# A change to a kernel

A Trainium2 kernel in raw Bass. Each change is traced through the code before it is run; then its result is given, and at the end why.

## The inputs

From the reference program:

~~~python
D_MODEL = 1024
BATCH = 1
SEQ = 256
DEPTH = 1
D_MIX = D_MODEL
GLA_HEADS = 4
GLA_DV = (D_MIX // 2) // GLA_HEADS
GLA_DK = GLA_DV // 2
GLA_LOWRANK = 16
GLA_TAU = 16.0
GLA_CHUNK = 16
ATT_HEADS = 8
ATT_HD = (D_MIX - GLA_HEADS * GLA_DV) // ATT_HEADS
DILATIONS = ((128, 1), (512, 4), (2048, 16))
ATT_BLOCK = 128
N_GROUPS = 4
EXPERTS_PER_GROUP = 8
N_EXPERTS = N_GROUPS * EXPERTS_PER_GROUP
TOP_K = 2
D_FF_EXPERT = 512
MOE_BLOCK = 128
EPS = 1e-6
GLA_QK = GLA_HEADS * GLA_DK
GLA_V = GLA_HEADS * GLA_DV
ATT_W = ATT_HEADS * ATT_HD
IN_SIZES = (GLA_QK, GLA_QK, GLA_V, GLA_V, GLA_LOWRANK, ATT_W, ATT_W, ATT_W)
IN_SPLITS = tuple(sum(IN_SIZES[:i + 1]) for i in range(len(IN_SIZES) - 1))
IN_COLS = sum(IN_SIZES)
CTX_LEN = 256
GRID_W = 64
CHUNK = 64
HG_DK = 128
HG_HEADS = D_MODEL // HG_DK
HG_DV = D_MODEL // HG_HEADS
HG_FDIM = HG_HEADS * HG_DK
HG_VDIM = HG_HEADS * HG_DV
ML_HEADS = 4
ML_DV = D_MODEL // ML_HEADS
ML_DK = ML_DV // 2
ML_QKDIM = ML_HEADS * ML_DK
def setup_inputs(seed=0):
    out = dict(first_inputs(seed))
    for name, value in second_inputs(seed + 1).items():
        if name != "x":
            out[name + "_2"] = value
    return out
def setup_inputs(seed=0):
    import zlib
    import numpy as np
    out = dict(_drawn_inputs(seed))
    spreads = {}
    factors = {'router_group_b': 6.566,
     'router_expert_b': 3.429,
     'ctx_2': 2.771,
     'b_ada_2': 2.693,
     'norm1_g_2': 8.0,
     'norm2_g_2': 11.787,
     'hg_lb_logits_2': 6.852,
     'hg_norm_g_2': 8.0,
     'ml_conv_b_2': 64.0,
     'ml_norm_g_2': 44.694,
     'b_group_2': 20.003,
     'b_router_2': 46.504,
     'final_norm_g_2': 7.995,
     'ml_conv_w_2': 6.702}
    for name, (base, spread) in spreads.items():
        noise = np.random.default_rng([zlib.crc32(name.encode()), seed]).standard_normal(out[name].shape)
        drawn = base * np.exp(spread * noise) if base else spread * noise
        out[name] = jnp.asarray(drawn.astype(out[name].dtype))
    for name, factor in factors.items():
        out[name] = (out[name] * factor).astype(out[name].dtype)
    return out
~~~

## The kernel

This version passes the check below. Parts that the changes do not touch are left out, as marked.

~~~python
from contextlib import ExitStack, contextmanager
import concourse.bass as bass
from concourse import mybir
ALU = mybir.AluOpType
ACT = mybir.ActivationFunctionType
AX_X = mybir.AxisListType.X
F32 = mybir.dt.float32
I32 = mybir.dt.int32
U8 = mybir.dt.uint8
P = 128
D = 1024
T = 256
TT = T // P
# ... lines 14 to 18 left out
AH, AHD = 8, 64
# ... lines 20 to 23 left out
NE, NG, EPG = 32, 4, 8
FF = 512
KF = FF // P
SLOTS = 32
# ... lines 28 to 30 left out
        self.sem, self.n = sem, 0
# ... lines 32 to 43 left out
        def sem(name):
            sems.append(nc.alloc_semaphore(tag + name))
            return sems[-1]
# ... lines 47 to 55 left out
    c.h = sb("residual", [P, TT, D])
    c.ident = sb("ident", [P, P])
    c.ones = sb("ones", [P, P])
# ... lines 59 to 69 left out
    c.ps = stack.enter_context(nc.psum_tensor("ps", [P, 8, BANK], F32))
    c.vch = Chain(stack.enter_context(nc.semaphore("vector_steps")))
# ... lines 72 to 82 left out
    c.S = c.states[:, 0:2 * D].rearrange("p (d n) -> p d n", d=2)
# ... lines 84 to 114 left out
def piece(c, slot, n=FF, k=KD):
# ... lines 116 to 118 left out
    slot = 3 * u + which
    if which == 2:
        src = W[2][0, e].rearrange("o (p k) f -> p o (k f)", k=KF)
    else:
        src = W[which][0, e].rearrange("o (p k) f -> p o (k f)", k=KD)
# ... lines 124 to 130 left out
def keep_busy(c, pe, bank, n):
    for _ in range(n):
        pe.matmul(c.ps[:, bank, 0:P], c.ident[:], c.ident[:], start=True, stop=True, skip_group_check=True)
# ... lines 134 to 136 left out
def mixer1(c, t, mod):
    nc, ps, h = c.nc, c.ps, c.h
    with phase(nc, "m1_") as (st, sb, sem):
# ... lines 140 to 165 left out
        AT = sb("AT", [P, GH, 4, P])
        cnt, add = (home[x].rearrange("p (t n) -> p t n", t=TT) for x in ("cnt", "add"))
# ... lines 168 to 199 left out
        s_zero, s_ident, s_iota, s_dist, s_AT0 = (sem(x) for x in ("half_made", "ident_made", "iota_made", "dist_made", "AT_zeroed"))
        s_sq, s_stat, s_rstd, s_n = sem("squares"), sem("stat"), sem("rstd"), sem("normed")
# ... lines 202 to 223 left out
        ADA, WO, NX = 6, 6 + NP_, 8 + NP_
# ... lines 225 to 239 left out
        def _(sp):
# ... lines 241 to 253 left out
            W = [t[x] for x in ("expert_w1", "expert_w3", "expert_w2")]
# ... lines 255 to 317 left out
        def _(pe):
# ... lines 319 to 500 left out
            for i2 in range(TT):
                for hd in range(GH):
                    for jt in range(i2 + 1):
                        last = pe.matmul(ps[:, i2, hd * P:(hd + 1) * P], AT[:, hd, jt * 2 + i2, :],
# ... lines 505 to 510 left out
            for tt in range(TT):
                pe.wait_ge(s_cat, tt + 1)
                for k in range(4):
                    last = pe.transpose(ps[:, 2 + tt, k * P:(k + 1) * P], n[:, tt, k * P:(k + 1) * P], c.ident[:])
# ... lines 515 to 655 left out
        def _(dve):
# ... lines 657 to 714 left out
            def weights(it):
# ... lines 716 to 720 left out
                dve.tensor_tensor(s, s, den[:, it, :][:, :, None].to_broadcast([P, AH, w]), ALU.mult).then_inc(s_P, 1)
# ... lines 722 to 739 left out
            def differences(l):
# ... lines 741 to 745 left out
                dve.tensor_tensor(Dl[:, l % 2].rearrange("p c (b e) -> p (c b) e", e=2 * L), g, ref, ALU.subtract).then_inc(s_D, 1)
            def gather_diag(l):
                dve.wait_ge(s_A, l + 1)
                mask = c.mask_d[:] if l == 0 else mask_f[:, min(l, len(LEVELS)) - 1, :]
                for par in range(2):
                    src = ps[:, 2 * (l % 2) + par, :].rearrange("p (hh i n) -> p hh i n", hh=2, i=2)
# ... lines 752 to 796 left out
def context(c, t, sb, sem, nT, sq, wide, kw):
    ps = c.ps
# ... lines 799 to 835 left out
    XW = T + 2
# ... lines 837 to 840 left out
    K = (two(sq[:, 0:512]), two(kwF[:, 2 * XW:2 * XW + 512]))
# ... lines 842 to 855 left out
    s_xt, s_n, s_raw, s_g, s_mv, s_rows = (sem("ctx_" + a) for a in ("x_tr", "nT", "raw", "gates", "moved", "rows_in"))
# ... lines 857 to 860 left out
    def sp_half(sp, v):
        g, second = unit(v)
        a = cols[g - 2]
        sp.dma_start(half[:, second, :].rearrange("p (k n) -> p k n", k=KD // 2),
                     t["w_in_2"][0, second * 512:second * 512 + 512, a:a + 512].rearrange("(k p) n -> p k n", p=P)).then_inc(s_w[second], 16)
        if g in ROWED and not second:
            sp.dma_start(brow2, t["b_in_2"][:, a:a + 512]).then_inc(s_row, 16)
    def sp_step(sp, i):
        for v in range(2, HALVES):
            if STEP[v - 2] + 2 == i:
                g, second = unit(v - 2)
# ... lines 872 to 881 left out
    def pe_transposes(pe):
        for b in range(4):
            for q in range(4):
                k, tt = 2 * b + q // 2, q % 2
                mm = pe.transpose(ps[:, b, q * P:(q + 1) * P], xc[:, tt, k * P:(k + 1) * P], c.ident[:])
            mm.then_inc(s_xt, 1)
    def act_rows(act):
        act.wait_ge(s_gm, 2)
        for b in range(4):
# ... lines 891 to 894 left out
            ins.then_inc(s_n, 1)
    def act_gates(act):
# ... lines 897 to 900 left out
        act.activation(LI, ps[0:MH, 6, :].rearrange("p (d n) -> p d n", d=2), ACT.Copy).then_inc(s_rows, 1)
        act.activation(LF, ps[0:MH, 7, :].rearrange("p (d n) -> p d n", d=2), ACT.Copy).then_inc(s_rows, 1)
    def pe_taken(pe):
        pe.wait_ge(c.s_small, SMALL)
        pe.wait_ge(s_n, 4)
# ... lines 906 to 918 left out
    def pe_early(pe, i, last=False):
        for what, g, r in late if last else early[i]:
# ... lines 921 to 929 left out
            elif what in ("mk_tr", "hf_tr"):
# ... lines 931 to 936 left out
                src = Kc[g] if what == "mk_tr" else K[r]
# ... lines 938 to 961 left out
    def pe_main(pe, i):
# ... lines 963 to 967 left out
        g, second = unit(v)
        kind = units[g][0]
        if v == 0:
            pe.wait_ge(s_rows, 2)
# ... lines 972 to 986 left out
        for b in (6, 7):
            if g in ROWED:
                for k in range(KD // 2):
                    k8 = 4 * second + k
                    mm = pe.matmul(ps[:, b, :], nT[:, k8, (b - 6) * P:(b - 5) * P], w[:, k, :], start=(k8 == 0), stop=(k8 == KD - 1),
                                   skip_group_check=True)
                if not second:
                    mm = pe.matmul(ps[:, b, :], c.ones[0:1, :], brow2, start=False, stop=False, skip_group_check=True)
            else:
                for j in range(2):
                    for k in range(KD // 2):
                        k8, at = 4 * second + k, (2 * (b - 6) + j) * P
                        mm = pe.matmul(ps[:, b, j * T:(j + 1) * T], w[:, k, at:at + P], nT[:, k8, :], start=(k8 == 0 and j == 0), stop=(k8 == KD - 1),
                                       skip_group_check=True)
# ... lines 1001 to 1004 left out
    def act_early(act, i, last=False):
# ... lines 1006 to 1032 left out
    def act_main(act, i):
# ... lines 1034 to 1037 left out
        g, second = unit(at_step[i])
# ... lines 1039 to 1046 left out
        for j in range(2):
# ... lines 1048 to 1055 left out
            else:
                d, h0 = a // 2, 4 * (a % 2) + 2 * j
                for h2 in range(2):
                    src = ps[:, b, h2 * T:(h2 + 1) * T]
# ... lines 1060 to 1063 left out
        link = lambda ins: c.vch(dve, ins)
        link(dve.memset(Vm[:, :, :, MDV:VW], 1.0))
        dve.memset(Xc, 0.0).then_inc(s_pad, 1)
    def dve_step(dve, i):
        link = lambda ins: c.vch(dve, ins)
        rev = lambda v, d: v[:, ::-1] if d else v
        if i == 1:
            dve.wait_ge(s_rows, 2)
# ... lines 1072 to 1076 left out
            dve.tensor_tensor(lbl[:], lbl[:], lbm[:, :, None, :].to_broadcast([P, 2, 2, HH]), ALU.subtract).then_inc(s_lb, 1)
# ... lines 1078 to 1113 left out
        if i in at_step and unit(at_step[i])[1] and units[unit(at_step[i])[0]][0] in ("mk", "hf"):
# ... lines 1115 to 1118 left out
            if kind == "mk":
                for j in range(2):
                    ch = 2 * a + j
                    src, dst = Xc[:, j * XW:j * XW + T + 4], Kc[g][:, j, :]
# ... lines 1123 to 1148 left out
    x.pe_taken, x.act_gates = pe_taken, act_gates
    x.act_rows, x.act_early, x.act_main = act_rows, act_early, act_main
    x.pe_transposes, x.pe_gates, x.pe_moves, x.pe_early, x.pe_main = pe_transposes, pe_gates, pe_moves, pe_early, pe_main
    x.dve_start, x.dve_step = dve_start, dve_step
    return x
def moe(c, t, w, last):
    nc, ps, h = c.nc, c.ps, c.h
    with phase(nc, w["tag"]) as (st, sb, sem):
        NR = NG + NE
        STATIC = NE - 2
        SETS = w["sets"]
        TURNS = STATIC // SETS
        mod, ready = w.get("mod"), w.get("ready")
        gain, shift = c.egain, c.eshift
        if mod is not None:
            gate_m = sb("gate_m", [P, 256])
        if last:
            free = h[:].rearrange("p t d -> p (t d)")
            wide, frow = free[:, 0:D].rearrange("p (v n) -> p v n", v=8), free[:, D:2 * D]
            srow, wrow = (free[:, a:a + 2 * T].rearrange("p (a n) -> p a n", a=2) for a in (0, 2 * T))
            cmp = frow[0:1, 0:(MAXBLK - NE) * NE].rearrange("p (b e) -> p b e", e=NE)
            tri = c.mask_x[:].rearrange("p l n -> p (l n)").bitcast(F32)[:, 0:P]
            more = sb("fifth_down", [P, KD * FF])
        else:
            kw = h[:].rearrange("p t d -> p (t d)").rearrange("p (d t n) -> p d t n", d=2, t=TT)
            frow = c.ctx_w[:, 0, 0:D]
            wide, srow, wrow = sb("wide", [P, 8, P]), sb("srow", [P, 2, T]), sb("wrow", [P, 2, T])
            cmp = c.ctx_big[0:1, 0:(MAXBLK - NE) * NE].rearrange("p (b e) -> p b e", e=NE)
            tri = sb("tri", [P, P])
# ... lines 1178 to 1183 stand in the diff
        n = sb("n", [P, TT, D])
        third = c.three if SETS == 3 else None
        if SETS == 3:
            nT, sq = third[:, 1, 0:KD * T].rearrange("p (k n) -> p k n", k=KD), third[:, 0, 0:D]
# ... lines 1188 to 1193 left out
        gl, el = lg[:, 0, :, 0:NG], lg[:, 1]
        ie = sb("iota_e", [P, NE])
        ip_i = sb("iota_p_i", [P, 1], I32)
        ibx = sb("iota_b", [1, MAXBLK - NE])
        gm = sb("gm", [P, TT])
        gidx = sb("gidx", [P, TT])
        gprob = sb("gprob", [P, TT])
        ghot = sb("ghot", [P, TT, NG])
        gtmp = sb("gtmp", [P, TT, NG])
        ies = sb("iota_fraction", [P, NE])
        top8 = sb("top8", [P, TT, 8])
# ... lines 1205 to 1210 stand in the diff
        cum = sb("cum", [P, NE])
        base = sb("base", [P, NE])
        eid = sb("eid", [1, MAXBLK - NE])
# ... lines 1214 to 1216 left out
        sp_ = sb("slot_of_partition", [P, 1])
        Gt = sb("Gt", [P, TT, SLOTS])
        Gtmp = sb("Gtmp", [P, TT, SLOTS])
        xg = sb("xg", [P, KD, SLOTS])
        xT = sb("xT", [P, KD, SLOTS])
# ... lines 1222 to 1225 left out
        x = context(c, t, sb, sem, nT, sq, wide, kw) if "context" in w else None
        s_frow, s_frt, s_fr, s_gm = sem("final_row_in"), sem("final_row_spread"), sem("final_row_ready"), sem("gate_in")
        s_first, s_uph, s_tot = [sem(f"first_half_in{j}") for j in range(2)], sem("half_up_done"), sem("totals_done")
        s_sq, s_stat, s_rstd, s_n = sem("squares"), sem("stat"), sem("rstd"), sem("normed")
# ... lines 1230 to 1235 stand in the diff
        s_half = [sem(f"second_half_in{j}") for j in range(4)]
        downs = [c.ring[:, 2, :], c.ring[:, 5, :]] + ([third[:, 2, :]] if SETS == 3 else []) + [c.states[:, 0:KD * FF]]
        downs.append(more[:])
        ROW_AT, ROW_IN = (5, 4) if last else (STATIC - 1, STATIC - 2)
# ... lines 1240 to 1246 stand in the diff
        s_up, s_gather, s_comb, s_xm, s_down = (sem(x) for x in (
            "up_done", "gather_done", "combine_done", "x_scaled", "down_done"))
        s_silu, s_xg, s_y = sem("silu_done"), sem("x_transposed"), sem("y_taken")
        s_g, s_gT, s_Gt, s_xT, s_Gw = (sem(x) for x in ("g_ready", "gT_ready", "Gt_ready", "xT_ready", "Gw_ready"))
# ... lines 1251 to 1253 left out
        VO = 5 if x is None else 6
        W = [t[w[x]] for x in ("w1", "w3", "w2")]
        acc = lambda tt, a, b: ps[:, a:b, tt * 256:(tt + 1) * 256]
        def count(eng):
            eng.wait_ge(s_table, 1)
            return eng.value_load(npair_i[0:1, 0:1], min_val=1, max_val=(MAXBLK - STATIC) // 2)
        block = st.enter_context(nc.Block())
        @block.sync
        def _(sp):
# ... lines 1263 to 1266 left out
            def load_expert(i):
                u, e, done = i % SETS, bass.ds(i, 1), i - SETS + 1
# ... lines 1269 to 1279 left out
                if i in DOWN_AFTER:
                    later = DOWN_AFTER[i]
                    sp.wait_ge(s_down, max(j for j in range(later) if down_at(j) == down_at(later)) + 1)
# ... lines 1283 to 1285 left out
            if mod is not None:
                for m in range(4):
                    at = 5 * D + m * 256
                    sp.dma_start(gate_m[32 * m:32 * m + 32, :], row_view(mod, at, at + 256, 32)).then_inc(s_gm, 16)
# ... lines 1290 to 1293 left out
            def load_last(u, e, done):
# ... lines 1295 to 1300 left out
                sp.wait_ge(s_down, done)
                load_one(c, sp, sems, u, 2, W, e)
            pairs = count(sp)
# ... lines 1304 to 1316 left out
            else:
                sp.wait_ge(s_up, 2 * pairs + STATIC)
                for p in (0, 1, 3):
                    m2_load(c, sp, t, p)
                sp.wait_ge(s_down, 2 * pairs + STATIC)
                m2_load(c, sp, t, 2)
        @block.gpsimd
        def _(pool):
            link = lambda ins: c.pch(pool, ins)
            pool.iota(ie[:], [[1, NE]], base=0, channel_multiplier=0, allow_small_or_imprecise_dtypes=True).then_inc(s_ie, 1)
            pool.wait_ge(s_ie, 1)
            pool.tensor_scalar(ies[:], ie[:], 1.0 / 1024, None, ALU.mult).then_inc(s_ie, 1)
            link(pool.iota(ibx[:], [[1, MAXBLK - NE]], base=0, channel_multiplier=0, allow_small_or_imprecise_dtypes=True))
            link(pool.iota(ip_i[:], [[0, 1]], base=0, channel_multiplier=1))
            link(pool.memset(tri[:], 1.0))
            pool.affine_select(out=tri[:], in_=tri[:], compare_op=ALU.is_gt, fill=0.0, base=0,
                               pattern=[[1, P]], channel_multiplier=-1).then_inc(s_iota, 1)
            if x is not None:
                x.pool_start(pool)
            if last:
# ... lines 1337 to 1343 left out
            pool.wait_ge(s_out, 2)
            link(pool.tensor_scalar(stat[:, 0, 2:4], stat[:, 0, 2:4], 1.0 / D, None, ALU.mult))
            link(pool.tensor_tensor(stat[:, 1, 2:4], stat[:, 1, 2:4], stat[:, 0, 2:4], ALU.add))
# ... lines 1347 to 1369 stand in the diff
                        mm = pe.matmul(ps[32 * j:32 * j + 32, 5, 0:256], Gt[:, tt, :], n[:, tt, j * 256:(j + 1) * 256],
                                       start=(tt == 0), stop=(tt == TT - 1))
                mm.then_inc(s_gather, 1)
            def combine():
                for tt in range(TT):
                    for m in range(4):
                        r = slice(32 * m, 32 * m + 32)
# ... lines 1377 to 1386 stand in the diff
                known = isinstance(i, int)
                down = down_at(i) if known else u
                w2 = downs[down].rearrange("p (k f) -> p k f", k=KF)
                pe.wait_ge(s_xT, i + 1)
                pe.wait_ge(s_g, i + 1)
                for k in range(KD):
                    if known and k == 0:
                        pe.wait_ge(s_w1[u], 16 * q + 16)
                        pe.wait_ge(s_w3[u], 16 * q + 16)
                        if i == SETS:
                            pe.wait_ge(s_first[0], 16)
                            pe.wait_ge(s_first[1], 16)
                    elif looped and k == 0:
                        pe.wait_ge(s_w1[u], 16 * q + (16 * (LOOPED // SETS) + 16))
                        pe.wait_ge(s_w3[u], 16 * q + (16 * (LOOPED // SETS) + 16))
                    elif not known and not looped and k % 4 == 0:
# ... lines 1403 to 1408 left out
                    for j in range(4):
                        mm = pe.matmul(ps[32 * j:32 * j + 32, 4, 0:256].rearrange("p (w f) -> p w f", w=2),
                                       xT[:, k, :], w13[:, :, k, j * P:(j + 1) * P],
# ... lines 1412 to 1430 stand in the diff
                pe.wait_ge(s_gT, i + 1)
                pe.wait_ge(s_xg, i + 2)
                if looped:
                    pe.wait_ge(s_w2[down], 16 * q + 16 * down_nth(LOOPED + u))
                else:
                    pe.wait_ge(s_w2[down], 16 * down_nth(i) if known else 16 * q + (16 * down_uses(u) + 16))
                for j in range(KF):
                    for m in range(4):
# ... lines 1439 to 1449 stand in the diff
                    x.pe_moves(pe)
                    x.pe_main(pe, i)
                if known and i == ROW_AT:
                    pe.wait_ge(s_rows, 1)
                    pe.wait_ge(s_rtk, 2)
                    if x is not None:
                        x.pe_ended(pe)
                    pe.wait_ge(s_frow, 16)
                    for half in range(2):
                        pe.matmul(ps[:, 6 + half, :], c.ones[0:1, :], frow[0:1, 512 * half:512 * half + 512], start=True, stop=True).then_inc(s_frt, 1)
            for i in range(STATIC if x is not None else LOOPED):
                expert(i, i // SETS, i % SETS)
            if x is None:
                with pe.Fori(0, (STATIC - LOOPED) // SETS) as q:
                    for u in range(SETS):
                        expert(SETS * q + (LOOPED + u), q, u, True)
            pairs = count(pe)
# ... lines 1467 to 1473 stand in the diff
                keep_busy(c, pe, 5, 26)
        @block.scalar
        def _(act):
            for tt in range(TT):
                act.activation(n[:, tt, :], h[:, tt, :], ACT.Copy, scale=c.hsq[:, tt:tt + 1]).then_inc(s_n, 1)
            act.wait_ge(s_gd, 1)
            act.activation(gtmp[:], gtmp[:], ACT.Exp).then_inc(s_ge, 1)
            if x is not None:
                x.act_rows(act)
            act.wait_ge(s_vd, 1)
            act.activation(gate[:, 1, :], gate[:, 0, :], ACT.Exp).then_inc(s_ve, 1)
            gated = ACT.Silu if x is None else ACT.Sigmoid
            act.activation(act_g[:], c.ones[:], gated).then_inc(s_y, 1)
            def expert(i):
                known = isinstance(i, int)
                act.wait_ge(s_up, i + 1)
                act.wait_ge(s_g, i + 1)
                act.wait_ge(s_y, i + 1)
                act.activation(act_g[:], ps[:, 4, 0:P], gated).then_inc(s_silu, 1)
                if x is not None and known:
                    x.act_early(act, i)
                def take_y():
                    act.wait_ge(s_down, i + 1)
                    act.wait_ge(s_comb, i + 1)
                    act.activation(y[:], ps[:, 5, 0:256], ACT.Copy).then_inc(s_y, 1)
                second = known and i == 1
                if x is not None and second:
# ... lines 1501 to 1515 left out
            pairs = count(act)
# ... lines 1517 to 1519 left out
            act.wait_ge(s_comb, 2 * pairs + (STATIC + 1))
# ... lines 1521 to 1534 left out
        def _(dve):
            link = lambda ins: c.vch(dve, ins)
            by_k = lambda v: v[:, 1, :, None].to_broadcast([P, KD, SLOTS])
            def take_x(j):
                dve.wait_ge(s_gather, j + 1)
                dve.transpose(xg[:], ps[:, 5, 0:256].rearrange("p (s k) -> p k s", k=KD)).then_inc(s_xg, 1)
                dve.wait_ge(s_xg, j + 1)
                if mod is None:
                    dve.tensor_tensor(xT[:], xg[:], by_k(gain), ALU.mult).then_inc(s_xT, 1)
                else:
                    dve.tensor_tensor(xT[:], xg[:], by_k(gain), ALU.mult).then_inc(s_xm, 1)
                    dve.wait_ge(s_xm, j + 1)
                    dve.tensor_tensor(xT[:], xT[:], by_k(shift), ALU.add).then_inc(s_xT, 1)
# ... lines 1548 to 1557 left out
            wide_of = lambda x, m: x[:, :, None].to_broadcast([P, TT, m])
            row_of = lambda x, m: x[:, None, 0:m].to_broadcast([P, TT, m])
            def below(dst, vals, bound, m):
                for tt in range(TT):
                    ins = dve.scalar_tensor_tensor(dst[:, tt, :], vals[:, tt, :], bound(tt), ies[:, 0:m], ALU.is_lt, ALU.add)
                return ins
            def at_index(dst, idx, base):
                for tt in range(TT):
# ... lines 1566 to 1645 stand in the diff
                    x.dve_start(dve)
                dve.tensor_copy(srow[:], ps[:, 6, :].rearrange("p (a n) -> p a n", a=2)).then_inc(s_rtk, 1)
                dve.tensor_copy(wrow[:], ps[:, 7, :].rearrange("p (a n) -> p a n", a=2)).then_inc(s_rtk, 1)
                dve.wait_ge(s_rtk, 2)
            def block_table():
                link(dve.tensor_tensor(cmp[:], ibx[0:1, :, None].to_broadcast([1, MAXBLK - NE, NE]),
                                       cum[0:1, None, :].to_broadcast([1, MAXBLK - NE, NE]), ALU.is_ge))
                link(dve.tensor_reduce(eid[:], cmp[:], AX_X, ALU.add))
                link(dve.tensor_scalar(eid_i[:, NE:], eid[:], float(NE - 1), None, ALU.min))
                link(dve.tensor_copy(eid_i[:, 0:NE], ie[0:1, :]))
                link(dve.tensor_scalar(npair[:], cum[0:1, NE - 1:NE], float(NE + 1 - STATIC), None, ALU.add))
                link(dve.tensor_copy(npair_i[:], npair[:]))
                dve.tensor_scalar(npair_i[:], npair_i[:], 1, None, ALU.logical_shift_right).then_inc(s_table, 1)
            def expert(i):
                def step(j, ins):
                    ins.then_inc(s_vo, 1)
                    dve.wait_ge(s_vo, i * VO + j)
                dve.wait_ge(s_silu, i + 1)
                if x is not None:
                    step(1, dve.tensor_tensor(act_g[:], act_g[:], ps[:, 4, 0:P], ALU.mult))
                spread = lambda v: v.rearrange("p (s k) -> p k s", k=KF)
                dve.tensor_tensor(g[:], spread(act_g[:]), spread(ps[:, 4, P:2 * P]), ALU.mult).then_inc(s_g, 1)
                dve.wait_ge(s_g, i + 2)
                if not isinstance(i, int) or i:
                    dve.wait_ge(s_down, i)
# ... lines 1671 to 1692 stand in the diff
                if isinstance(i, int) and i == 4:
                    block_table()
                if mod is not None:
                    dve.wait_ge(s_down, i + 1)
                    dve.tensor_tensor(y[:], ps[:, 5, 0:256], gate_m[:], ALU.mult).then_inc(s_y, 1)
            if mod is not None:
                dve.wait_ge(s_gm, 64)
            for i in range(STATIC):
                expert(i)
            pairs = count(dve)
            with dve.Fori(0, pairs) as q:
                for u in range(2):
                    expert(2 * q + (STATIC + u))
            dve.wait_ge(s_comb, 2 * pairs + (STATIC + 1))
            by_m = lambda ap: ap.rearrange("p (m n) -> p m n", m=4)
            if not last:
                dve.wait_ge(s_fr, 2)
                for m in range(4):
# ... lines 1711 to 1713 left out
                    dve.tensor_tensor(h[:, :, cs], ps[:, m, :].rearrange("p (t n) -> p t n", t=TT),
                                      frow[:, None, cs].to_broadcast([P, TT, 256]), ALU.mult).then_inc(s_end, 1)
# ... lines 1716 to 1723 left out
            link(dve.tensor_reduce(stat[:, 0, 0:TT], part[:], AX_X, ALU.add))
# ... lines 1725 to 1744 left out
def mixer2(c, t, mod):
    nc, ps, h = c.nc, c.ps, c.h
    with phase(nc, "m2_") as (st, sb, sem):
# ... lines 1748 to 1752 left out
        S, C, mctx, lb, oml = c.S, c.C, c.mctx, c.lb, c.oml
# ... lines 1754 to 1762 left out
        F = FT[:, 0:4096].rearrange("p (d a n) -> p d a n", d=2, a=HH)
        tot = FT[:, 4128:4128 + 2048]
        K = s4.rearrange("p (d a n) -> p d a n", d=2, a=HH)
        AT = s5.rearrange("p (a q n) -> p a q n", a=HH, q=4)
# ... lines 1767 to 1772 left out
        gate = s4[:, 0:2 * D].rearrange("p (t n) -> p t n", t=TT)
# ... lines 1774 to 1776 left out
        X = FT[:, 0:8 * PADW].rearrange("p (a n) -> p a n", a=8)
        QK = FT[:, 2080:4128].rearrange("p (a n) -> p a n", a=8)
# ... lines 1779 to 1784 left out
        gate_m = Qb[:, 0:2 * D].rearrange("p (t n) -> p t n", t=TT)
# ... lines 1786 to 1814 left out
        tri = sb("tri", [P, 2, P])
# ... lines 1816 to 1823 left out
        s_gm, s_n, s_n1, s_hsc, s_tr, s_nTa, s_nTd, s_nTp = (sem(a) for a in (
# ... lines 1825 to 1829 left out
        s_ys, s_yr, s_silu, s_y, s_ytr, s_ya = (sem(a) for a in ("y_stat", "y_rstd", "hg_gate", "y_ready", "y_tr", "yaT"))
        s_pick = sem("ml_pick")
        s_pad, s_g, s_raw, s_mv, s_rows, s_az, s_ln, s_max, s_ex, s_cols, s_ctk = (sem("ml_" + a) for a in (
            "padded", "gates", "raw", "moved", "rows_in", "az", "ln", "max", "exps", "cols", "cols_taken"))
        s_x, s_xtk, s_cv, s_qk, s_v, s_vtk, s_gate = (sem("ml_" + a) for a in ("qk", "qk_taken", "conv", "qk_silu", "tok", "tok_taken", "gate"))
# ... lines 1835 to 1877 left out
        def _(sp):
# ... lines 1879 to 1881 left out
            W = [t[x] for x in ("w_gate_2", "w_up_2", "w_down_2")]
# ... lines 1883 to 1899 left out
        def _(pool):
# ... lines 1901 to 1938 left out
            pool.wait_ge(s_y, 2)
# ... lines 1940 to 1956 left out
            pool.memset(rw[:, :, NG:NE], 0.0).then_inc(s_rpad, 1)
            pool.memset(rb[:, NG:NE], 0.0).then_inc(s_rpad, 1)
            pool.dma_start(rw[:, :, NE:RW], t["w_router_2"][0].rearrange("(k p) e -> p k e", p=P)).then_inc(s_rw, 16)
            pool.dma_start(rw[:, :, 0:NG], t["w_group_2"][0].rearrange("(k p) e -> p k e", p=P)).then_inc(s_rw, 16)
            pool.dma_start(rb[:, 0:NG], row_view(t["b_group_2"], 0, NG)).then_inc(s_rb, 16)
            pool.dma_start(rb[:, NE:RW], row_view(t["b_router_2"], 0, NE)).then_inc(s_rb, 16)
            pool.tensor_tensor(halves, c.ident[:, 0:RW], c.ident[:, RW:P], ALU.add).then_inc(s_rpad, 1)
            pool.wait_ge(c.s_gain, 3 * GAIN)
            pool.tensor_copy(shw, c.eshift[:, 0, :][:, :, None].to_broadcast([P, KD, P])).then_inc(s_shw, 1)
# ... lines 1966 to 1968 left out
            pool.dma_start(g1, row_view(mod, 2 * D, 3 * D)).then_inc(s_g1, 16)
# ... lines 1970 to 1974 left out
            pool.tensor_tensor(rw, rw, c.egain[:, 0, :][:, :, None].to_broadcast([P, KD, RW]), ALU.mult).then_inc(s_rwg, 1)
# ... lines 1976 to 1983 left out
        def _(pe):
            for tt in range(TT):
                pe.wait_ge((s_n, s_n1)[tt], 1)
# ... lines 1987 to 2085 left out
            pe.wait_ge(s_rows, 2)
# ... lines 2087 to 2111 left out
            pe.wait_ge(s_y, 2)
# ... lines 2113 to 2208 left out
            def router(ks, tokens):
                for k in ks:
                    j = k % 2
                    mm = pe.matmul(ps[RW * j:RW * j + RW, 4, tokens], rw[:, k, :], hT[:, k, tokens], start=(k < 2), stop=(k >= KD - 2),
                                   skip_group_check=True)
# ... lines 2214 to 2237 left out
        def _(act):
# ... lines 2239 to 2320 left out
            def take_filler(f):
                i, j = divmod(f, 4)
                act.wait_ge(s_fl, f + 1)
                src = ps[:, 2 + f % 2, 0:T]
# ... lines 2325 to 2716 left out
    mod = nc.dram_tensor("modulation_rows", (2, 6 * 1024), _mybir.dt.from_np(_np.dtype("float32"))).ap()
# ... lines 2718 to 2720 left out
~~~

## The check

Each version is built for the chip and then run in the instruction-level simulator with its race detector on. The run must end, and the outputs must be finite and agree with the reference within bounds. A version can fail by a data race, a semaphore race, a deadlock, NaN or inf, wrong values, a read of memory that it has not written, or a refusal by the build. The simulator fills memory that was never written with NaN and refuses most reads of bytes that still belong to an earlier tile.

## Change 1, to the kernel above

~~~diff
--- before.py
+++ after.py
@@ -1178,6 +1178,7 @@
             more = sb("fourth_down", [P, KD * FF])
         route = sb("routing", [P, 2 * T])
         Gw2, GwT = route[:, 0:T], route[:, T:2 * T]
+        pos_ps, pos0_ps, tot_ps = ps[:, 7, 256:256 + 2 * NE], ps[:, 7, 384:384 + TT], ps[:, 6, 256:256 + NE]
         by_expert = lambda a, b: route[:, a * NE:b * NE].rearrange("p (t e) -> p t e", e=NE)
         em, pos, etmp, both = by_expert(0, 2), by_expert(6, 8), by_expert(12, 14), by_expert(14, 16)
         hot, lg = (route[:, a * NE:(a + 4) * NE].rearrange("p (x t e) -> p x t e", x=2, t=TT) for a in (2, 8))
@@ -1205,6 +1206,7 @@
         topi = sb("topi", [P, TT])
         gate = sb("gate", [P, 2, TT])
         slot = sb("slot", [P, 2, TT])
+        hot0, pos0 = slot[:, 0, :], gate[:, 1, :]
         over = etmp
         nblk = sb("nblk", [P, NE])
         nblk_i = sb("nblk_i", [P, NE], I32)
@@ -1230,6 +1232,7 @@
         s_tr, s_nTa, s_nTd, s_lg, s_lgtk = sem("tr"), sem("nT_even"), sem("nT_odd"), sem("lg_done"), sem("lg_taken")
         s_gd, s_ge, s_vd, s_ve, s_iota, s_ie = (sem(x) for x in ("gdiff", "gexp", "vdiff", "vexp", "iota", "iota_experts"))
         s_hot, s_pos, s_slot, s_rows, s_rtk = (sem(x) for x in ("hot", "pos_done", "slots", "rows_done", "rows_taken"))
+        s_hot0, s_pos0 = sem("first_hot"), sem("first_pos_done")
         s_table = sem("block_table")
         sems = w["sems"]
         s_w1, s_w3, s_w2 = sems[0:3 * SETS:3], sems[1:3 * SETS:3], sems[2:3 * SETS:3] + sems[3 * SETS:]
@@ -1240,7 +1243,8 @@
         AGAIN = (0, 1, 3) if SETS == 2 else (2, 0, 1)
         down_at = lambda i: i if i < len(downs) else AGAIN[(i - len(downs)) % len(AGAIN)]
         DOWN_AFTER = {2: 4, 3: 5, 5: 6, 6: 7, 7: 8, 8: 9, 9: 10} if SETS == 2 else {}
-        DOWN_AFTER.update((i, i) for i in range(11 if SETS == 2 else 5, STATIC))
+        DOWN_AFTER.update(((i, i) for i in range(11, STATIC)) if SETS == 2 else
+                          ((i, {3: 6, 5: 5}.get(i, i + 1)) for i in range(3, STATIC - 1) if i != 4))
         LOOPED = 6
         down_nth = lambda i: sum(down_at(j) == down_at(i) for j in range(i + 1))
         down_uses = lambda u: sum(down_at(j) == u for j in range(STATIC))
@@ -1347,23 +1351,23 @@
             link(pool.tensor_tensor(c.hsq[:], stat[:, 1, 2:4], c.neg_half[:, 0:TT], ALU.pow))
         @block.tensor
         def _(pe):
-            def residual():
-                for m in range(4):
+            def residual(ms=range(4)):
+                for m in ms:
                     mm = pe.matmul(ps[:, m, :].rearrange("p (t n) -> p t n", t=TT), c.ident[:], h[:, :, m * 256:(m + 1) * 256],
                               start=True, stop=False, skip_group_check=True)
-                mm.then_inc(s_comb, 1)
-            if x is not None:
-                x.pe_transposes(pe)
-                keep_busy(c, pe, 7, 11)
-            else:
-                residual()
-                keep_busy(c, pe, 7, 4)
-            pe.wait_ge(s_hot, 1)
-            pe.wait_ge(s_iota, 1)
-            pe.matmul(ps[:, 4, 0:2 * NE], tri[:], both[:].rearrange("p t e -> p (t e)"), start=True, stop=False, skip_group_check=True)
-            pe.matmul(ps[:, 4, NE:2 * NE], c.ones[:], both[:, 0, :], start=False, stop=True, skip_group_check=True).then_inc(s_pos, 1)
-            pe.matmul(ps[:, 6, 0:NE], c.ones[:], both[:, 0, :], start=True, stop=False, skip_group_check=True)
-            pe.matmul(ps[:, 6, 0:NE], c.ones[:], both[:, 1, :], start=False, stop=True, skip_group_check=True).then_inc(s_tot, 1)
+                if ms[-1] == 3:
+                    mm.then_inc(s_comb, 1)
+            def first_positions():
+                pe.wait_ge(s_hot0, 1)
+                pe.wait_ge(s_iota, 1)
+                pe.matmul(pos0_ps, tri[:], hot0, start=True, stop=False, skip_group_check=True)
+                pe.matmul(pos0_ps[:, 1:2], c.ones[:], hot0[:, 0:1], start=False, stop=True, skip_group_check=True).then_inc(s_pos0, 1)
+            def positions():
+                pe.wait_ge(s_hot, 1)
+                pe.matmul(pos_ps, tri[:], both[:].rearrange("p t e -> p (t e)"), start=True, stop=False, skip_group_check=True)
+                pe.matmul(pos_ps[:, NE:2 * NE], c.ones[:], both[:, 0, :], start=False, stop=True, skip_group_check=True).then_inc(s_pos, 1)
+                pe.matmul(tot_ps, c.ones[:], both[:, 0, :], start=True, stop=False, skip_group_check=True)
+                pe.matmul(tot_ps, c.ones[:], both[:, 1, :], start=False, stop=True, skip_group_check=True).then_inc(s_tot, 1)
             def gather():
                 for tt in range(TT):
                     for j in range(4):
@@ -1377,10 +1381,24 @@
                         mm = pe.matmul(ps[:, m, tt * 256:(tt + 1) * 256], GwT[r, tt * P:(tt + 1) * P], y[r, :],
                                        start=False, stop=False, skip_group_check=True)
                 mm.then_inc(s_comb, 1)
+            if x is not None:
+                x.pe_transposes(pe)
+                keep_busy(c, pe, 7, 2)
+            else:
+                residual((0, 1))
+            first_positions()
+            if x is not None:
+                keep_busy(c, pe, 7, 6)
+            else:
+                residual((2,))
             pe.wait_ge(s_n, 2)
             pe.wait_ge(s_Gt, 1)
             gather()
-            keep_busy(c, pe, 7, 4)
+            if x is not None:
+                keep_busy(c, pe, 7, 8)
+            else:
+                residual((3,))
+                keep_busy(c, pe, 7, 3)
             def expert(i, q, u, looped=False):
                 here = c.ring[:, 3 * u:3 * u + 3, :] if u < 2 else third[:]
                 w13 = here[:, 0:2, :].rearrange("p w (k f) -> p w k f", k=KD)
@@ -1412,19 +1430,24 @@
                                        start=(k == 0), stop=(k == KD - 1))
                     if known and i == 0 and k == KD // 2 - 1:
                         mm.then_inc(s_uph, 1)
+                        positions()
                 mm.then_inc(s_up, 1)
                 first, second = known and i == 0, known and i == 1
-                if first:
-                    if x is not None:
-                        x.pe_taken(pe)
-                        residual()
-                elif x is not None and known:
+                if x is not None and second:
+                    x.pe_taken(pe)
+                    residual()
+                if x is not None and known and not first:
                     x.pe_early(pe, i)
                 pe.wait_ge(s_Gt, i + 2)
                 pe.wait_ge(s_y, i + 1)
                 gather()
+                if second:
+                    pe.wait_ge(s_slot, 1)
+                    for v in range(8):
+                        mm = pe.transpose(ps[:, 6 + v // 4, (v % 4) * P:(v % 4 + 1) * P], wide[:, v, :], c.ident[:])
+                    mm.then_inc(s_rows, 1)
                 if not first:
-                    pe.wait_ge(s_Gw, i + 1)
+                    pe.wait_ge(s_Gw, i)
                     combine()
                     if x is not None and known and not second:
                         x.pe_main(pe, i)
@@ -1439,11 +1462,6 @@
                         mm = pe.matmul(ps[32 * m:32 * m + 32, 5, 0:256], gT[:, j, :],
                                        w2[:, j, m * 256:(m + 1) * 256], start=(j == 0), stop=(j == KF - 1))
                 mm.then_inc(s_down, 1)
-                if first:
-                    pe.wait_ge(s_slot, 1)
-                    for v in range(8):
-                        mm = pe.transpose(ps[:, 6 + v // 4, (v % 4) * P:(v % 4 + 1) * P], wide[:, v, :], c.ident[:])
-                    mm.then_inc(s_rows, 1)
                 if x is not None and second:
                     pe.wait_ge(s_rtk, 2)
                     x.pe_gates(pe)
@@ -1467,7 +1485,7 @@
             with pe.Fori(0, pairs) as q:
                 for u in range(2):
                     expert(2 * q + (STATIC + u), q, u)
-            pe.wait_ge(s_Gw, 2 * pairs + (STATIC + 1))
+            pe.wait_ge(s_Gw, 2 * pairs + STATIC)
             pe.wait_ge(s_y, 2 * pairs + (STATIC + 1))
             combine()
             if not last:
@@ -1566,80 +1584,82 @@
                     ins = dve.scalar_tensor_tensor(dst[:, tt, :], ies[:], idx[:, tt:tt + 1], base[:, tt, :], ALU.is_equal, ALU.add)
                 return ins
             link(dve.tensor_reduce(gm[:], gl, AX_X, ALU.max))
+            for tt in range(TT):
+                ins = dve.max(top8[:, tt, :], el[:, tt, 0:EPG])
+            link(ins)
+            link(dve.tensor_tensor(slot[:, 1, :], el[:, :, 0], top8[:, :, 1], ALU.is_ge))
+            link(dve.tensor_tensor(hot0, gl[:, :, 0], gm[:], ALU.is_ge))
+            dve.tensor_tensor(hot0, hot0, slot[:, 1, :], ALU.mult).then_inc(s_hot0, 1)
             link(below(gtmp, gl, lambda tt: gm[:, tt:tt + 1], NG))
             link(dve.tensor_reduce(gidx[:], gtmp[:], AX_X, ALU.min))
+            dve.tensor_tensor(gtmp[:], gl, wide_of(gm, NG), ALU.subtract).then_inc(s_gd, 1)
             for tt in range(TT):
                 ins = dve.tensor_scalar(ghot[:, tt, :], ies[:, 0:NG], gidx[:, tt:tt + 1], -1e30, ALU.not_equal, ALU.mult)
             link(ins)
+            dve.wait_ge(s_pos0, 1)
+            link(dve.tensor_copy(pos0, pos0_ps))
+            for tt in range(TT):
+                ins = dve.tensor_scalar(Gt[:, tt, :], ie[:], pos0[:, tt:tt + 1], hot0[:, tt:tt + 1], ALU.is_equal, ALU.mult)
+            ins.then_inc(s_Gt, 1)
             by_group = lambda v: v[:].rearrange("p t (g e) -> p (t g) e", g=NG)
             link(dve.tensor_tensor(by_group(em), by_group(el), ghot[:].rearrange("p t g -> p (t g)")[:, :, None].to_broadcast([P, TT * NG, EPG]), ALU.add))
             for tt in range(TT):
                 ins = dve.max(top8[:, tt, :], em[:, tt, :])
             link(ins)
+            dve.wait_ge(s_Gt, 1)
+            dve.tensor_tensor(gate[:, 0, :], top8[:, :, 1], top8[:, :, 0], ALU.subtract).then_inc(s_vd, 1)
             below(etmp, em, lambda tt: top8[:, tt, 0:1], NE)
             link(below(pos, em, lambda tt: top8[:, tt, 1:2], NE))
+            take_x(0)
             link(dve.tensor_reduce(topi[:], etmp[:], AX_X, ALU.min))
             dve.tensor_tensor(hot[:, 0], row_of(ies, NE), wide_of(topi, NE), ALU.is_equal)
             link(at_index(em, topi, pos))
             link(dve.tensor_reduce(gidx[:], em[:], AX_X, ALU.min))
             at_index(both, gidx, hot[:, 0]).then_inc(s_hot, 1)
-            dve.tensor_tensor(gtmp[:], gl, wide_of(gm, NG), ALU.subtract).then_inc(s_gd, 1)
             dve.tensor_tensor(hot[:, 1], row_of(ies, NE), wide_of(gidx, NE), ALU.is_equal)
-            dve.tensor_tensor(gate[:, 0, :], top8[:, :, 1], top8[:, :, 0], ALU.subtract).then_inc(s_vd, 1)
-            dve.wait_ge(s_ge, 1)
-            link(dve.tensor_reduce(gprob[:], gtmp[:], AX_X, ALU.add))
             dve.wait_ge(s_iota, 1)
             link(dve.tensor_scalar(ip_i[:], ip_i[:], SLOTS - 1, None, ALU.bitwise_and))
+            def early_one_hot(e):
+                for tt in range(TT):
+                    ins = dve.tensor_scalar(Gt[:, tt, :], ie[:], pos[:, tt, e:e + 1], both[:, tt, e:e + 1], ALU.is_equal, ALU.mult)
+                ins.then_inc(s_Gt, 1)
             dve.wait_ge(s_pos, 1)
-            link(dve.tensor_copy(pos[:], ps[:, 4, 0:2 * NE].rearrange("p (t e) -> p t e", t=TT)))
-            for tt in range(TT):
-                ins = dve.tensor_scalar(Gt[:, tt, :], ie[:], pos[:, tt, 0:1], both[:, tt, 0:1], ALU.is_equal, ALU.mult)
-            ins.then_inc(s_Gt, 1)
+            link(dve.tensor_copy(pos[:], pos_ps.rearrange("p (t e) -> p t e", t=TT)))
+            early_one_hot(1)
             dve.wait_ge(s_tot, 1)
-            link(dve.tensor_scalar(nblk[:], ps[:, 6, 0:NE], float(SLOTS - 1), float(SLOTS), ALU.add, ALU.max))
+            link(dve.tensor_scalar(nblk[:], tot_ps, float(SLOTS - 1), float(SLOTS), ALU.add, ALU.max))
             link(dve.tensor_copy(nblk_i[:], nblk[:]))
             link(dve.tensor_scalar(nblk_i[:], nblk_i[:], SLOTS.bit_length() - 1, None, ALU.logical_shift_right))
             link(dve.tensor_scalar(nblk[:], nblk_i[:], 1.0, None, ALU.subtract))
-            link(dve.tensor_tensor_scan(cum[:], c.ones[:, 0:NE], nblk[:], 0.0, ALU.mult, ALU.add))
-            link(dve.tensor_tensor(base[:], cum[:], nblk[:], ALU.subtract))
-            link(dve.tensor_tensor(base[:], base[:], ie[:], ALU.subtract))
-            take_x(0)
-            link(dve.tensor_scalar(base[:], base[:], float(SLOTS), float(SLOTS * (NE - 1)), ALU.mult, ALU.add))
-            link(dve.tensor_scalar(over[:], pos[:], float(SLOTS), None, ALU.is_ge))
-            link(dve.tensor_tensor(over[:], over[:], row_of(base, NE), ALU.mult))
-            link(dve.scalar_tensor_tensor(pos[:], row_of(ie, NE), float(SLOTS), pos[:], ALU.mult, ALU.add))
-            link(dve.tensor_tensor(pos[:], pos[:], over[:], ALU.add))
-            for ch in range(2):
-                link(dve.tensor_tensor(etmp[:], hot[:, ch], pos[:], ALU.mult))
-                link(dve.tensor_reduce(slot[:, ch, :], etmp[:], AX_X, ALU.add))
-            def one_hots(link):
-                for tt in range(TT):
-                    ins = dve.tensor_scalar(Gtmp[:, tt, :], ie[:], slot[:, 0, tt:tt + 1], None, ALU.is_equal)
-                link(ins)
-                for tt in range(TT):
-                    ins = dve.scalar_tensor_tensor(Gt[:, tt, :], ie[:], slot[:, 1, tt:tt + 1], Gtmp[:, tt, :], ALU.is_equal, ALU.add)
-                ins.then_inc(s_Gt, 1)
-            dve.wait_ge(s_ve, 1)
-            link(dve.tensor_scalar(gate[:, 0, :], gate[:, 1, :], 1.0, None, ALU.add))
-            link(dve.tensor_tensor(gate[:, 0, :], gate[:, 0, :], gprob[:], ALU.mult))
-            link(dve.reciprocal(gate[:, 0, :], gate[:, 0, :]))
-            link(dve.tensor_tensor(gate[:, 1, :], gate[:, 0, :], gate[:, 1, :], ALU.mult))
-            if last:
-                dve.wait_ge(s_comb, 1)
-                dve.wait_ge(s_n, 2)
-            for v in range(8):
-                src = (slot, gate)[v // 4][:, (v // 2) % 2, v % 2:v % 2 + 1]
-                ins = dve.tensor_copy(wide[:, v, :], src.to_broadcast([P, P]))
-            ins.then_inc(s_slot, 1)
-            link(dve.memset(GwT[:], 0.0))
-            dve.memset(Gw2[:], 0.0).then_inc(s_Gw, 1)
-            dve.wait_ge(s_slot, 1)
-            link(dve.tensor_scalar(slot[:], slot[:], -float(SLOTS), None, ALU.add))
-            dve.wait_ge(s_gather, 1)
-            one_hots(link)
-            dve.wait_ge(s_Gt, 2)
-            link(dve.tensor_scalar(slot[:], slot[:], -float(SLOTS), None, ALU.add))
-            link(dve.tensor_copy(sp_[:], ip_i[:]))
+            def slots_and_gates():
+                link(dve.tensor_tensor_scan(cum[:], c.ones[:, 0:NE], nblk[:], 0.0, ALU.mult, ALU.add))
+                link(dve.tensor_tensor(base[:], cum[:], nblk[:], ALU.subtract))
+                link(dve.tensor_tensor(base[:], base[:], ie[:], ALU.subtract))
+                link(dve.tensor_scalar(base[:], base[:], float(SLOTS), float(SLOTS * (NE - 1)), ALU.mult, ALU.add))
+                link(dve.tensor_scalar(over[:], pos[:], float(SLOTS), None, ALU.is_ge))
+                link(dve.tensor_tensor(over[:], over[:], row_of(base, NE), ALU.mult))
+                dve.wait_ge(s_Gt, 3)
+                link(dve.scalar_tensor_tensor(pos[:], row_of(ie, NE), float(SLOTS), pos[:], ALU.mult, ALU.add))
+                link(dve.tensor_tensor(pos[:], pos[:], over[:], ALU.add))
+                for ch in range(2):
+                    link(dve.tensor_tensor(etmp[:], hot[:, ch], pos[:], ALU.mult))
+                    link(dve.tensor_reduce(slot[:, ch, :], etmp[:], AX_X, ALU.add))
+                dve.wait_ge(s_ge, 1)
+                link(dve.tensor_reduce(gprob[:], gtmp[:], AX_X, ALU.add))
+                dve.wait_ge(s_ve, 1)
+                link(dve.tensor_scalar(gate[:, 0, :], gate[:, 1, :], 1.0, None, ALU.add))
+                link(dve.tensor_tensor(gate[:, 0, :], gate[:, 0, :], gprob[:], ALU.mult))
+                link(dve.reciprocal(gate[:, 0, :], gate[:, 0, :]))
+                link(dve.tensor_tensor(gate[:, 1, :], gate[:, 0, :], gate[:, 1, :], ALU.mult))
+                if last:
+                    dve.wait_ge(s_comb, 1)
+                    dve.wait_ge(s_n, 2)
+                for v in range(8):
+                    src = (slot, gate)[v // 4][:, (v // 2) % 2, v % 2:v % 2 + 1]
+                    ins = dve.tensor_copy(wide[:, v, :], src.to_broadcast([P, P]))
+                ins.then_inc(s_slot, 1)
+                dve.wait_ge(s_slot, 1)
+                link(dve.tensor_copy(sp_[:], ip_i[:]))
             def rows():
                 dve.wait_ge(s_rows, 1)
                 if x is not None:
@@ -1671,22 +1691,27 @@
                 dve.transpose(gT[:], g[:]).then_inc(s_gT, 1)
                 take_x(i + 1)
                 dve.wait_ge(s_gather, i + 2)
-                for tt in range(TT):
-                    ins = dve.tensor_scalar(Gtmp[:, tt, :], ie[:], slot[:, 0, tt:tt + 1], None, ALU.is_equal)
-                step(VO - 4, ins)
-                for tt in range(TT):
-                    ins = dve.scalar_tensor_tensor(Gt[:, tt, :], ie[:], slot[:, 1, tt:tt + 1], Gtmp[:, tt, :],
-                                                   ALU.is_equal, ALU.add)
-                ins.then_inc(s_Gt, 1)
-                if isinstance(i, int) and i == 0:
+                begin = isinstance(i, int) and i == 0
+                if begin:
+                    early_one_hot(2)
+                    slots_and_gates()
                     rows()
+                    step(VO - 4, dve.tensor_scalar(slot[:], slot[:], -2.0 * SLOTS, None, ALU.add))
+                else:
+                    for tt in range(TT):
+                        ins = dve.tensor_scalar(Gtmp[:, tt, :], ie[:], slot[:, 0, tt:tt + 1], None, ALU.is_equal)
+                    step(VO - 4, ins)
+                    for tt in range(TT):
+                        ins = dve.scalar_tensor_tensor(Gt[:, tt, :], ie[:], slot[:, 1, tt:tt + 1], Gtmp[:, tt, :],
+                                                       ALU.is_equal, ALU.add)
+                    ins.then_inc(s_Gt, 1)
                 dve.wait_ge(s_comb, i + 1)
                 step(VO - 3, dve.scalar_tensor_tensor(GwT[:], srow[:, 0, :], sp_[:, 0:1], wrow[:, 0, :], ALU.is_equal, ALU.mult))
                 step(VO - 2, dve.scalar_tensor_tensor(Gw2[:], srow[:, 1, :], sp_[:, 0:1], wrow[:, 1, :], ALU.is_equal, ALU.mult))
                 dve.tensor_tensor(GwT[:], GwT[:], Gw2[:], ALU.add).then_inc(s_Gw, 1)
                 dve.wait_ge(s_Gt, i + 3)
                 step(VO - 1, dve.tensor_scalar(slot[:], slot[:], -float(SLOTS), None, ALU.add))
-                dve.wait_ge(s_Gw, i + 2)
+                dve.wait_ge(s_Gw, i + 1)
                 step(VO, dve.tensor_scalar(sp_[:], sp_[:], float(SLOTS), None, ALU.add))
                 if x is not None and isinstance(i, int):
                     x.dve_step(dve, i)
~~~

### Trace

1. The diff, in order.
 - Three PSUM views are named: `pos_ps` (bank 7, 256:320), `pos0_ps` (bank 7, 384:386) and `tot_ps` (bank 6, 256:288).
 - `hot0` and `pos0` alias `slot[:, 0, :]` and `gate[:, 1, :]`. Semaphores `s_hot0` and `s_pos0` are new.
 - `DOWN_AFTER` changes for SETS == 3.
 - PE: `residual(ms)`, `first_positions` and `positions` are defined, and the preamble is reordered.
 - PE: `positions` moves into expert 0's up loop, `residual` with context moves to expert 1, and the eight row transposes move from the end of expert 0 to expert 1 after `gather()`. The `s_Gw` waits drop by one.
 - DVE: the routing is reordered, with `early_one_hot`, `slots_and_gates`, and `rows()` in expert 0 ahead of the Gw work. The two GwT/Gw2 memsets go.

2. First one-hot. DVE writes `hot0` in three steps: `slot[:, 1, :]`, then `hot0`, then the product with `then_inc(s_hot0, 1)`. PE waits `s_hot0` 1 and `s_iota` 1, then runs two matmuls into `pos0_ps`. The second adds token tile 0's count to column 1, where the first matmul set the written bit. DVE waits `s_pos0` 1 and copies. `pos0` is gate row 1, which ACT overwrites with Exp only after `s_vd`, and DVE raises `s_vd` after `dve.wait_ge(s_Gt, 1)`. That wait closes the alias.

3. Could bank 7 be used by two engines at once? With context, PE issues `keep_busy(c, pe, 7, 6)` right after `first_positions()`, while DVE waits only on `s_pos0` before `tensor_copy(pos0, pos0_ps)`. Columns 0:128 and 384:386 are disjoint, but the Trainium skill's PSUM page says that a TensorE write and a VectorE read of one bank and quadrant collide whatever the columns. Nothing orders these filler matmuls with the copy. DVE has `below`, two reductions or subtractions and two `ghot` operations to do first, so overlap depends on time. This is a possible fault. Without context, `residual((2,))` writes bank 2, and the gather waits `s_Gt` 1, after the copy.

4. One-hot counts. Before the experts `s_Gt` reaches 1 (expert 0) and 2 (`early_one_hot(1)`). DVE expert 0 waits `s_gather` 2, then `early_one_hot(2)` makes it 3. PE waits 2 in expert 0 and 3 in expert 1, so each gather takes the right tile. DVE expert 1 makes it 4, and its `wait_ge(s_Gt, 4)` agrees. `pos` is rewritten only after `wait_ge(s_Gt, 3)`. The slot base also agrees: `-2.0 * SLOTS` and then `-SLOTS` give -96 before expert 1 writes the tile of expert 3.

5. Gw counts. The memset increment is gone. DVE expert 0 makes `s_Gw` 1, PE expert 1 waits 1, DVE waits `i + 1`, and the final wait is `2 * pairs + STATIC`. All agree. GwT is fully written by the `scalar_tensor_tensor` before the add reads it, so no memset is missed. It covers route columns 256:512, where `both` sits at 448:512. `both` was last read by `early_one_hot(2)` and by the `positions` matmuls behind `s_tot`.

6. `positions` within expert 0. PE waits `s_hot` 1 between up steps 3 and 4, with bank 4 open as its own accumulation. DVE raises `s_hot` after `take_x(0)`, which needs `s_gather` 1, already issued on PE. `pos_ps` and `tot_ps` use banks 7 and 6, so bank 4's group keeps its bits. No cycle arises there.

7. Could the moved transposes form a cycle? PE expert 1 now reads, in order: `pe.wait_ge(s_Gt, i + 2)`, `pe.wait_ge(s_y, i + 1)`, `gather()`, `pe.wait_ge(s_slot, 1)`, eight transposes, `mm.then_inc(s_rows, 1)`. With i = 1 the second wait needs `s_y` 2. ACT supplies the first increment with `act.activation(act_g[:], c.ones[:], gated).then_inc(s_y, 1)`. The second must mean that y of expert 0 has been taken from bank 5.

8. Who supplies the second increment? Without `mod`, `take_y` on ACT waits `s_down` 1 and `s_comb` 1. With context, `residual()` in PE expert 1 precedes the `s_y` wait, so that y can be taken. The placement of the `take_y` call lies in left-out lines.

9. With `mod` the second increment is printed at the end of DVE's `expert`: `dve.wait_ge(s_down, i + 1)`, then `dve.tensor_tensor(y[:], ps[:, 5, 0:256], gate_m[:], ALU.mult).then_inc(s_y, 1)`. DVE expert 0 reaches that line only after the `begin` branch, whose `rows()` opens with `dve.wait_ge(s_rows, 1)`. The trip runs thus:
 - DVE expert 0 raises `s_g` to 2, `s_gT` to 1 and `s_xT` to 2, raises `s_Gt` to 3 and `s_slot` to 1, then stops at `s_rows` 1.
 - PE expert 0 ends with `s_down` 1, no longer followed by the transposes.
 - PE expert 1 runs its up matmuls, passes `s_Gt` 3, and stops at `s_y` 2 with the value at 1.
 - ACT expert 1 waits `s_y` 2 as well and cannot help.
 Before the change `s_rows` came at the end of PE expert 0, with only `s_y` 1 needed, so DVE passed `rows()` and reached the y product.

10. Could another increment lift `s_y` to 2? The final `pe.wait_ge(s_y, 2 * pairs + (STATIC + 1))` counts one initial increment and one per expert. An ACT `take_y` beside DVE's product would double that count and write y twice, so the printed counts leave room for none. The `mod` form is in use as far as the printed lines show: `gate_m` is allocated and loaded, and `modulation_rows` is created for the second block, whose expert layer carries the gate. The w dictionaries are left out.

11. `DOWN_AFTER` for SETS == 3: keys 3, 5, 6 and up are issued at i = 6 → 3, 5 → 5, otherwise one expert later. PE and the loader share `down_at`, and the load waits for the previous reader in `s_down`. The issue point of 4 is left out, and nothing printed contradicts it.

12. Weighing. The bank 7 meeting in step 3 depends on time and on a bank rule over disjoint columns. The cycle in step 9 holds on every schedule in the layer with `mod`: PE waits for y of expert 0 before making rows, and DVE waits for rows before taking y. The forecast is that the run stops there.

Verdict before the run: it deadlocks (chance of passing: 6 in 100).

### Result

The version failed with a data race.

~~~text
PsumBankConflict: PSUM bank conflict (core 0): DVE READ(ps) and the earlier PE WRITE(ps) both use PSUM bank 7, partitions 0-31, and nothing orders them: the earlier instruction is PE instruction #485 and engine DVE is only synchronized with PE instructions through #479.
Prior Instruction I-1475 :  PE Matmult out=[dt.float32@ps_set+3584:[[4096, 128], [1, 128]]] in=[dt.float32@ident_set:[[128, 128], [1, 128]], dt.float32@ident_set:[[128, 128], [1, 128]]] start_tensor_calc=True stop_tensor_calc=True tile_size=(128, 128) tile_position=(0, 0) 
Current Instruction I-4848 : DVE TensorCopy wait:S[e1_first_pos_done]>=1 out=[dt.float32@e1_gate_set+2:[[4, 128], [1, 2]]] in=[dt.float32@ps_set+3968:[[4096, 128], [1, 2]]]  update:S[vector_steps]++1
~~~

## Trying a fix

Step 3 found it: the PE write at 3584 is `keep_busy(c, pe, 7, 6)`, bank 7 column 0; the DVE read at 3968, column 384, waits only `e1_first_pos_done`. Bank 6 has no reader yet. Step 9's cycle is mended too: rows precede the `s_y` wait.

~~~diff
--- before.py
+++ after.py
@@ -1389,5 +1389,5 @@
             first_positions()
             if x is not None:
-                keep_busy(c, pe, 7, 6)
+                keep_busy(c, pe, 6, 6)
             else:
                 residual((2,))
@@ -1439,7 +1439,4 @@
                 if x is not None and known and not first:
                     x.pe_early(pe, i)
-                pe.wait_ge(s_Gt, i + 2)
-                pe.wait_ge(s_y, i + 1)
-                gather()
                 if second:
                     pe.wait_ge(s_slot, 1)
@@ -1447,4 +1444,7 @@
                         mm = pe.transpose(ps[:, 6 + v // 4, (v % 4) * P:(v % 4 + 1) * P], wide[:, v, :], c.ident[:])
                     mm.then_inc(s_rows, 1)
+                pe.wait_ge(s_Gt, i + 2)
+                pe.wait_ge(s_y, i + 1)
+                gather()
                 if not first:
                     pe.wait_ge(s_Gw, i)
~~~

The six fillers now write bank 6, which is read only after `s_tot`, behind later PE matmuls. The transposes need only `s_slot` 1, which DVE raises after expert 0's gather, so `rows()` returns and the gated y follows; no count changes. Bank 6 is likely free of other readers here. Left-out context lines and the changed `DOWN_AFTER` loads could still hide a fault, but a pass is more likely than not. Chance of passing: 77 in 100.

The patched version passed the check.

The passing run confirms that the message's conflict is gone and that no other fault stops the version; no chip ran it. The bank change cures the race: fillers and copy use different banks, and both stay free to overlap. The transposes move ahead of `gather()`, so that gather also waits for `s_slot`, in part giving up the change's order. No run tested that hunk alone. "Likely free of other readers" guessed at left-out lines.

## Why change 1 failed

The deciding rule, from the Trainium skill's PSUM page, goes by bank and quadrant: disjoint columns do not separate a TensorE write from a VectorE read. A semaphore raised by one matmul orders nothing issued after it. Before the change, positions were read from bank 4 and totals from bank 6, while the fillers wrote bank 7.

A chip can be harmed: by that page, an actual overlap raises `PSUM_COLLISION` and mostly returns wrong data. If PE is late, for example at `s_iota`, DVE already stands at `s_pos0` and the copy can meet the fillers.

The trace in hindsight. Step 3 had the exact pair, then called it "a possible fault" because "overlap depends on time". Step 12 ranked it below the cycle on that ground. The assumption was that the race must occur in time. The checker asks only whether something orders the two accesses, and step 3 had itself found that "nothing orders these filler matmuls with the copy". The checker's report is therefore certain in any layer with context, if no earlier failure stops the run.

Which layer runs first was not weighed either. The six fillers are issued under `x is not None`, whereas the cycle needs `mod`, which the trace itself placed in the second block.

The cycle of steps 7 to 10 follows from the printed lines, but was not run to its stop. The patched version does not have it: in expert 1 the transposes come before the `s_y` wait and need only `s_slot` 1, so DVE passes `rows()` and raises `s_y` to 2 after `s_down` 1.

Step 11 also turned a direction round, without effect on the result. In `later = DOWN_AFTER[i]` the key is the loader's step and the value is the expert whose down weights are loaded, so the entries with `i + 1` issue each load one loader step earlier than the old entries `(i, i)` did, not later.

To carry over. When a result moves into a PSUM bank that filler matmuls write, check that every filler issued after the awaited matmul is ordered with the VectorE read, whatever the columns. A missing order is a certain failure in this checker, so rank it by which layer runs first.
